# A change to a kernel

A Trainium2 kernel in raw Bass. Each change is traced through the code before it is run; then its result is given, and at the end why.

## The inputs

From the reference program:

~~~python
D_MODEL = 1024
BATCH = 1
SEQ = 512
DEPTH = 1
GRID_W = 64
NA_WIDTH = D_MODEL // 2
NA_HEADS = 8
NA_HEAD_DIM = NA_WIDTH // NA_HEADS
WIN_ROWS_MAX = 8
WIN_COLS = 16
POOL_WIDTH = D_MODEL - NA_WIDTH
POOL_WINDOWS = (2, 4, 8, 16)
POOL_GROUPS = len(POOL_WINDOWS)
POOL_GROUP_DIM = POOL_WIDTH // POOL_GROUPS
MIX_WIDTH = NA_WIDTH + POOL_WIDTH
IN_WIDTH = 3 * NA_WIDTH + POOL_WIDTH
D_FF = -(-8 * D_MODEL // (3 * 256)) * 256
EPS = 1e-6
HEAD_DIM = 64
N_HEADS = 8
N_KV_HEADS = 2
GROUP = N_HEADS // N_KV_HEADS
WINDOW = 128
BLOCK = 128
ATTN_SCALE = HEAD_DIM ** -0.5
ATTN_WIDTH = N_HEADS * HEAD_DIM
KV_WIDTH = N_KV_HEADS * HEAD_DIM
CONV_GROUPS = 8
CONV_WIDTH = CONV_GROUPS * 64
CONV_K = 3
IN_WIDTH_2 = ATTN_WIDTH + 2 * KV_WIDTH + 3 * CONV_WIDTH + 2 * D_MODEL
D_FF_2 = 2816
FFN_CONV_K = 3
NORM_EPS = 1e-5
_drawn_inputs = setup_inputs
def setup_inputs(seed=0):
    out = dict(first_inputs(seed))
    for name, value in second_inputs(seed + 1).items():
        if name != "x":
            out[name + "_2"] = value
    return out
def setup_inputs(seed=0):
    import zlib
    import numpy as np
    out = dict(_drawn_inputs(seed))
    spreads = {}
    factors = {'norm1_g': 3.579,
     'q_norm_g': 8.0,
     'k_norm_g': 8.0,
     'rpb': 5.164,
     'pool_scale': 4.05,
     'norm2_g': 3.542,
     'mix_norm_2': 3.828,
     'b_in_2': 3.375,
     'sinks_2': 64.0,
     'ffn_norm_2': 23.24,
     'final_norm_2': 7.721}
    for name, (base, spread) in spreads.items():
        noise = np.random.default_rng([zlib.crc32(name.encode()), seed]).standard_normal(out[name].shape)
        drawn = base * np.exp(spread * noise) if base else spread * noise
        out[name] = __import__('jax').numpy.asarray(drawn.astype(out[name].dtype))
    for name, factor in factors.items():
        out[name] = (out[name] * factor).astype(out[name].dtype)
    return out
~~~

## The kernel

This version passes the check below. Parts that the changes do not touch are left out, as marked.

~~~python
from contextlib import ExitStack
import concourse.bass as bass
from concourse import mybir
ALU = mybir.AluOpType
ACT = mybir.ActivationFunctionType
F32 = mybir.dt.float32
F32R = mybir.dt.float32r
AX_X = mybir.AxisListType.X
P = 128
MASKED = -1e30
def two_blocks(
    nc, x, norm1_g, w_in, q_norm_g, k_norm_g, rpb, w_pool, pool_scale, w_out, norm2_g, w_gate, w_up,
    w_down, mix_norm_2, w_in_2, b_in_2, sinks_2, conv_w_2, w_attn_branch_2, w_conv_branch_2,
    w_out_2, ffn_norm_2, w_up_2, ffn_conv_w_2, w_down_2, final_norm_2, out,
):
    T, D = x.shape[1], x.shape[2]
    KC = D // P
    NT = T // P
    F = w_gate.shape[2]
    FC = F // P
    assert (T, D, F, w_up_2.shape[2]) == (512, 1024, 2816, 2 * F)
    HALF = KC * P
    GROUPS = [(g, min(KC, FC - g)) for g in range(0, FC, KC)]
    HEADS, HD = 8, 64
    GRID = 64
    ROWS = T // GRID
    RB, CB = rpb.shape[2], rpb.shape[3]
    UNITS = 16
# ... lines 29 to 31 left out
    FFN_PANELS = FC + len(GROUPS) * D // 256
    IN2 = FFN1 + FFN_PANELS
    MIX2 = IN2 + 9
    OUT2 = MIX2 + 2 * KC
    FFN2 = OUT2 + D // 256
    PANELS = FFN2 + FFN_PANELS
    with ExitStack() as ctx:
        def sb(name, shape, dt=F32):
            return ctx.enter_context(nc.sbuf_tensor(name, shape, dt))
        def sem(name):
            return ctx.enter_context(nc.semaphore(name))
        ps = ctx.enter_context(nc.psum_tensor("ps", [P, 8, 512], F32))
# ... lines 44 to 73 left out
        mid = sb("mid", [P, 14400])
        vec_of = {}
        vec_loads = []
        V_ROWS = [0, 0, 0]
        def vector_rows(name, tile, src):
            vec_of[name] = sum(V_ROWS[:tile]) + V_ROWS[tile]
            vec_loads.append((tile, V_ROWS[tile], src))
            V_ROWS[tile] += src.shape[0]
# ... lines 82 to 88 left out
        Q_ROW = V_ROWS[0]
        V_ROWS[0] += 2
        taps = ffn_conv_w_2[0].rearrange("t (r c) -> t r c", c=P)
        FR = 2 * FC
# ... lines 93 to 95 left out
        NV = sum(V_ROWS)
        vec = sb("vec", [P, NV])
        def col(name, i=0):
            return vec[:, bass.ds(vec_of[name] + i, 1)]
# ... lines 100 to 106 left out
        PAD = 8
        U = T + 2 * PAD
# ... lines 109 to 112 left out
        BR = 256
# ... lines 114 to 123 left out
        CZ = T + 4
# ... lines 125 to 127 left out
        merged = mid[:, 0:4096]
        branch = mid[:, 4096:5120].rearrange("p (b s) -> p b s", b=2)
        gates = mid[:, 5120:6144].rearrange("p (b s) -> p b s", b=2)
# ... lines 131 to 144 left out
        mm_done = sem("mm_done")
        evacuated = sem("evacuated")
# ... lines 147 to 197 left out
        gate_done = sem("gate_done")
        mix_step = sem("mix_step")
# ... lines 200 to 213 left out
        def chunk(t, k):
            return t[:, bass.ds(k * T, T)]
        def low_of(t):
            return t.bitcast(F32)
        def bank(n, m):
            return ps[:, (2 * (n % 2) if n >= 0 else 6) + m, :]
        def static(n):
            return isinstance(n, int)
        def ffn_plan(base):
            plan, n = [], base
            for f0, nf in GROUPS:
                plan.append((n, n + nf, f0, nf))
                n += nf + D // 256
            return plan
        SPAN = UNITS + 3
        def beside(first, count, units):
            steps = [(n, m, k) for n in range(first, first + count) for m in range(2)
                     for k in range(0, KC, 2)]
            cut = [len(steps) * u // units for u in range(units + 1)]
            return [steps[a:b] for a, b in zip(cut, cut[1:])] + [[] for _ in range(SPAN - units)]
# ... lines 234 to 238 left out
        SUMS_AT = {0: (0, (0,)), 4: (1, (0,)), 5: (1, (1,)), 8: (2, (0,)), 9: (2, (1,)), 10: (2, (2,)),
                   12: (3, (0,)), 13: (3, (1,)), 14: (3, (2,)), 15: (3, (3,))}
        MEANS_AT, POOL_AT = {2: 0, 6: 1, 11: 2, 16: 3}, {4: 0, 8: 1, 13: 2, 18: 3}
        AFTER = 2
        BESIDE2 = beside(IN2 + 4, 5, SPAN) + [[] for _ in range(AFTER)]
        IN2_ORDER = (0, 1, 2, 3, 5, 7, 6, 8, 4)
        CONV_PART = {IN2 + 3: (0, 0), IN2 + 4: (1, 0), IN2 + 5: (2, 0),
                     IN2 + 6: (1, 1), IN2 + 7: (2, 1), IN2 + 8: (0, 1)}
        def ends(part):
            return [u for u, steps in enumerate(BESIDE2) for n, m, k in steps
                    if CONV_PART[n][0] == part and k == KC - 2]
        CX_END, CB_END = ends(2), [0, 0] + ends(0)
        CONV_AT = [(x + 1, x + 2, max(x + 3, y + 1), max(x + 3, y + 1) + 1) for x, y in zip(CX_END, CB_END)]
        def probs(p, u):
            return p[:, u % 4, :] if u % 4 < 2 else sq[:, u % 4 - 2, :]
        def unit1(u):
            return 2 * (u // 4) + u % 2, ((3, 0), (1, 2))[u // 2 % 2]
        def keys1(b):
            return (b - 1, b) if b else (0, 3)
        def unit2(u):
            return 2 * (u // 4) + u % 2, ((0, 1), (2, 3))[u // 2 % 2]
        assert (PANELS - 1) % 2 == 0
        Y_BANKS = (2, 4, 6, 0)
        def inner(ap):
            return ap.rearrange("p (w x) -> p w x", x=GRID)[:, :, 8:56].rearrange("p w (b c) -> p b w c", c=16)
        def border(ap):
            return ap.rearrange("p (w e c) -> p w e c", e=8, c=8)[:, :, 0:8:7, :]
        def rows_up(ap, dim):
            dims = [list(d) for d in ap.ap]
            offset = ap.offset + (ROWS - 1) * dims[dim][0]
            dims[dim][0] = -dims[dim][0]
            return bass.AP(ap.tensor, offset, dims)
        def inner_q(ap):
            return rows_up(ap[:, P:T].rearrange("p (b c w) -> p b w c", b=3, c=16), 2)
        def border_q(ap):
            return rows_up(ap[:, 0:P].rearrange("p (e c w) -> p w e c", e=2, c=8), 1)
        def by_chunk(ap):
            return ap.rearrange("p (w j c) -> p j w c", j=4, c=16)
        def twice(ap):
            return bass.AP(ap.tensor, ap.offset, [list(ap.ap[0]), [0, 2], list(ap.ap[-1])])
        block = ctx.enter_context(nc.Block())
        @block.sync
        def _(sp):
            def load_x(e):
                c = slice(e * D // 2, (e + 1) * D // 2)
                for t in range(NT):
                    sp.dma_start(x_in[:, t, c], x[0, t * P:(t + 1) * P, c]).then_inc(x_landed[e][t], 16)
            def load(n, s, srcs, chunks=KC):
                for m, src in enumerate(srcs):
                    if static(n) and (n, m) == (0, 1):
                        load_x(1)
                    if not static(n) or n >= 2:
                        sp.wait_ge(w_lo_ready, 2 * n + m - 3)
                    sp.dma_start(
                        w_stage[:, s, m * HALF:(m + 1) * HALF].rearrange("p (k c) -> p k c", c=P)[:, 0:chunks, :],
                        src.rearrange("(k p) c -> p k c", p=P)).then_inc(w_landed[s][m], 16)
            def cols(w, c):
                return w[:, bass.ds(c, P)]
            def load_pairs(n0, panels, w, c0):
                with sp.Fori(0, panels // 2) as i:
                    for j in range(2):
                        c = c0 + i * 512 + j * 256
                        load(n0 + 2 * i + j, (n0 + j) % 2, [cols(w, c), cols(w, c + P)],
                             w.shape[0] // P)
            def load_ffn(base, w_g, w_u, up0, w_d):
                for n0, nd, f0, nf in ffn_plan(base):
                    with sp.Fori(0, nf // 2) as i:
                        for j in range(2):
                            c = i * 256 + (f0 + j) * P
                            load(n0 + 2 * i + j, (n0 + j) % 2, [cols(w_g, c), cols(w_u, c + up0)])
                    load_pairs(nd, D // 256, w_d[f0 * P:(f0 + nf) * P, :], 0)
# ... lines 310 to 312 left out
            for tile, r, src in vec_loads[1:]:
                sp.dma_start(vec_rows[r:r + src.shape[0], tile, :], src).then_inc(vec_landed, 16)
            for i, g in enumerate((q_norm_g, k_norm_g)):
                for e in range(2):
                    sp.dma_start(vec_rows[Q_ROW + i:Q_ROW + i + 1, 0, e * HD:(e + 1) * HD], g)\
                      .then_inc(vec_landed, 16)
            sp.dma_start(sink[:, :], bass.AP(sinks_2.tensor, sinks_2.offset, [[0, P], [1, HEADS]]))\
              .then_inc(vec_landed, 16)
            for n in range(2, 4):
                load(IN1 + n, n % 2, [cols(w_in[0], n * 256), cols(w_in[0], n * 256 + P)])
            sp.wait_ge(bias_cleared, 1)
            run = (ROWS - 1) * CB + 16
            for c in range(16):
                for dst, shift, first in ((bias_in, c, 7), (bias_in_edge, 0, 15 - c)):
                    sp.dma_start(dst[c * ROWS:(c + 1) * ROWS, :, shift:shift + run],
                                 bass.AP(rpb.tensor, rpb.offset + first,
                                         [[CB, ROWS], [RB * CB, HEADS], [1, run]])).then_inc(bias_landed, 16)
            sp.dma_start(w_pool_sb[:, :, :], w_pool[0].rearrange("g c d -> c g d")).then_inc(pool_w_landed, 16)
            load_pairs(IN1 + 4, 4, w_in[0], 1024)
            load_pairs(OUT1, D // 256, w_out[0], 0)
            load_ffn(FFN1, w_gate[0], w_up[0], 0, w_down[0])
            for i, p in enumerate(IN2_ORDER):
                load(IN2 + i, (IN2 + i) % 2, [cols(w_in_2[0], 256 * p), cols(w_in_2[0], 256 * p + P)])
            with sp.Fori(0, KC) as i:
                c = i * P
                load(MIX2 + 2 * i, MIX2 % 2,
                     [cols(w_attn_branch_2[0], c), cols(w_conv_branch_2[0], c)], 4)
                load(MIX2 + 2 * i + 1, (MIX2 + 1) % 2,
                     [cols(w_in_2[0], c + 2304), cols(w_in_2[0], c + 2304 + D)])
            load_pairs(OUT2, D // 256, w_out_2[0], 0)
            load_ffn(FFN2, w_up_2[0], w_up_2[0], F, w_down_2[0])
            for t in range(NT):
                sp.wait_ge(y_vec, t + 1)
                sp.wait_ge(y_act, t + 1)
                sp.dma_start(out[0, t * P:(t + 1) * P, :], y_out[:, t, :]).then_inc(out_landed, 16)
            sp.wait_ge(out_landed, 16 * NT)
        @block.gpsimd
        def _(pool):
            def select(ap, in_, base, pattern, mult, cmp=ALU.is_ge, fill=MASKED):
                return pool.affine_select(out=ap, in_=in_, compare_op=cmp, fill=fill, base=base,
                                          pattern=pattern, channel_multiplier=mult)
            def low_part(n, s):
                for m in range(2):
                    pool.wait_ge(w_hi_ready, 2 * n + m + 1)
                    c = slice(m * HALF, (m + 1) * HALF)
                    pool.tensor_tensor(w_lo[:, s, c], w_stage[:, s, c], low_of(w_hi[:, s, c]),
                                       ALU.subtract).then_inc(w_lo_ready, 1)
            pool.memset(ident[:, :], 0.0).then_inc(const_step, 1)
            pool.wait_ge(const_step, 1)
            select(ident[:, :], ident[:, :], 0, [[-1, P]], 1, ALU.not_equal, 1.0).then_inc(const_step, 1)
# ... lines 363 to 409 left out
        def _(act):
            tile, r, src = vec_loads[0]
            act.dma_start(vec_rows[r:r + src.shape[0], tile, :], src).then_inc(norm1_landed, 16)
            def wait_apart(signal, value):
                act.wait_ge(signal, value)
                act.sem_inc(waits_passed, 1)
            def high_part(n, s, m):
                act.wait_ge(w_landed[s][m], 8 * n - 8 * s + 16)
                if not static(n) or n >= 2:
                    act.wait_ge(mm_done, 2 * n + m - 3)
                c = slice(m * HALF, (m + 1) * HALF)
                act.activation(w_hi[:, s, c], w_stage[:, s, c], ACT.Copy).then_inc(w_hi_ready, 1)
            def ahead(n, s, blocks=(0, 1)):
                if not static(n) or n + 2 < PANELS:
                    for m in blocks:
                        high_part(n + 2, s, m)
            def norm_chunk(r, m, par, gain):
                act.activation(chunk(h_hi, m), chunk(xT, m), ACT.Copy, scale=col(gain, m)).then_inc(x_scaled, 1)
                if r or m >= 2:
                    wait_apart(sq_added, KC * r + m - 1)
                act.activation(sq[:, par, :], chunk(xT, m), ACT.Square).then_inc(x_squared, 1)
            def norm_root(r):
                act.wait_ge(norm_summed, r + 1)
                e = 0 if r < 2 else 1
                act.activation(rms[:, :], ps[:, 4, :], ACT.Sqrt, scale=1.0 / D,
                               bias=eps[:, e:e + 1]).then_inc(norm_rooted, 1)
# ... lines 436 to 438 left out
            for m in range(KC):
                act.wait_ge(x_ready, m + 1)
                act.activation(chunk(h_hi, m), chunk(xT, m), ACT.Copy, scale=col("norm1", m)).then_inc(x_scaled, 1)
                if m < 2:
                    high_part(0, 0, m)
# ... lines 444 to 447 left out
            def qk_squares(n):
                for c in (2 * n, 2 * n + 1):
                    act.wait_ge(evacuated, c + 1)
                    if c >= 2:
                        act.wait_ge(qk_summed, c - 1)
                    act.activation(p1[:, c % 2, :], (q1 if c < 4 else k1)[:, c % 4, :],
                                   ACT.Square).then_inc(qk_squared, 1)
            act.wait_ge(eps_ready, 1)
            def qk_roots(n):
                for c in (2 * n, 2 * n + 1):
                    act.wait_ge(qk_summed, c + 1)
                    if c >= 2:
                        act.wait_ge(qk_ready, c - 1)
                    act.activation(pt1[:, c % 2, :], ps[:, 5 + c % 2, :], ACT.Sqrt,
                                   scale=1.0 if c < 4 else 1.0 / HD,
                                   bias=eps[:, 2:3] if c < 4 else eps[:, 0:1]).then_inc(qk_rooted, 1)
# ... lines 464 to 473 left out
            def exps(u, p):
                act.wait_ge(scores_read, u + 1)
                for i in range(2):
                    q = probs(p, u)[:, i * 256:(i + 1) * 256]
                    act.activation(q, q, ACT.Exp, scale=-1.0, bias=neg_max[:, u % 2, i:i + 1],
                                   accum_out=exp_sum[:, u % 2, i:i + 1]).then_inc(exp_done, 1)
            def copy_pt(u, pt):
                act.wait_ge(probs_turned, u + 1)
                if u >= 2:
                    act.wait_ge(pv_done, u - 1)
                act.activation(pt[:, u % 2, :], ps[:, 6, :], ACT.Copy).then_inc(pt_ready, 1)
            for u in range(SPAN):
# ... lines 486 to 489 left out
                if u >= 6 and u % 4 == 2:
                    a = (u - 6) // 4
                    act.wait_ge(pv_done, 4 * a + 4)
                    act.activation(inner(chunk(g_hi, a)), inner_q(ps[:, 7, :]), ACT.Copy)
                    act.activation(border(chunk(g_hi, a)), border_q(ps[:, 7, :]), ACT.Copy).then_inc(heads_hi, 1)
                for n, m, k in BESIDE1[u]:
                    if k == KC - 2:
# ... lines 497 to 502 left out
            def update_norm(n0, r, gain):
                with act.Fori(0, 2) as i:
                    for j in range(2):
                        n = n0 + 2 * i + j
                        for e in range(2):
                            m = 4 * i + 2 * j + e
                            if gain != "final":
                                ahead(n, (n0 + j) % 2, [e])
                            wait_apart(evacuated, 2 * n + e + 1)
                            if gain == "final":
                                act.activation(chunk(yT, m), chunk(xT, m), ACT.Copy, scale=col(gain, m))\
                                   .then_inc(y_scaled, 1)
                                wait_apart(sq_added, KC * r + m - 1)
                                act.activation(sq[:, e, :], chunk(xT, m), ACT.Square).then_inc(x_squared, 1)
                            else:
                                norm_chunk(r, m, e, gain)
            def ffn(base, r, second):
                done = FC if second else 0
                for gi, (n0, nd, f0, nf) in enumerate(ffn_plan(base)):
                    if gi == 0:
                        norm_root(r)
                    with act.Fori(0, nf // 2) as i:
                        for j in range(2):
# ... lines 526 to 529 left out
                            ahead(n, (n0 + j) % 2)
                            wait_apart(evacuated, 2 * n + 1)
                            if second:
                                c = f0 + j + 2 * i
                                act.activation(gate, f_in[:, j, 2:2 + T], ACT.Copy,
                                               scale=col("fconv2", c)).then_inc(f_tap_act, 1)
                                wait_apart(evacuated, 2 * n + 2)
                                act.activation(up, f_in[:, 2 + j, 2:2 + T], ACT.Copy,
                                               scale=col("fconv2", c + FC)).then_inc(f_tap_act, 1)
                                act.wait_ge(f_tap_vec, 4 * (f - FC) + 3)
                            act.activation(gate, gate, ACT.Silu).then_inc(f_silu, 1)
                            wait_apart(f_prod, f + 1)
                            act.activation(chunk(g_hi, 2 * i + j), up, ACT.Copy).then_inc(f_hi, 1)
                    if gi < len(GROUPS) - 1:
                        with act.Fori(0, 2) as i:
# ... lines 545 to 554 left out
            def add_bias(ap, n, m, b):
                act.wait_ge(evacuated, 2 * n + m + 1)
                act.activation(ap, ap, ACT.Identity, bias=col("b_in", b)).then_inc(in2_biased, 1)
            norm_root(2)
# ... lines 559 to 564 left out
            for u in range(SPAN + AFTER):
# ... lines 566 to 569 left out
                                   bias=sink[:, unit2(u)[0]:unit2(u)[0] + 1]).then_inc(sink_done, 1)
                if 2 <= u < UNITS + 2:
                    copy_pt(g - 2, pt2)
                if u >= 6 and u % 4 == 2:
                    a = (u - 6) // 4
                    act.wait_ge(pv_done, UNITS + 4 * a + 4)
                    act.activation(chunk(g_hi, a), ps[:, 7, :], ACT.Copy).then_inc(heads_hi, 1)
                for c, at in enumerate(CONV_AT):
                    if u == at[0]:
                        act.wait_ge(cz_ready, c + 1)
                        act.activation(cy[:, c % 2, :], cz[:, c % 2, 2:2 + T], ACT.Copy,
                                       scale=col("conv", 8 + c)).then_inc(tap_act, 1)
                    elif u == at[2]:
                        act.wait_ge(conv_gated, c + 1)
                        act.activation(chunk(g_hi, 4 + c), cy[:, c % 2, :], ACT.Copy).then_inc(conv_hi, 1)
                for n, m, k in BESIDE2[u]:
                    if k == KC - 2:
                        ahead(n, n % 2, [m])
                        part, half = CONV_PART[n]
                        if part == 2:
                            add_bias(cx[:, m, :], n, m, 14 + 2 * half + m)
            def gate_pair(m):
                for e in range(2):
                    wait_apart(evacuated, 2 * MIX2 + 4 * m + 3 + e)
                    act.activation(gates[:, e, :], gates[:, e, :], ACT.Sigmoid,
                                   bias=col("b_in", 18 + KC * e + m)).then_inc(gate_done, 1)
            def merged_high(m):
                act.wait_ge(mix_step, 3 * m + 3)
                act.activation(chunk(g_hi, m), chunk(merged, m), ACT.Copy).then_inc(merged_hi, 1)
            with act.Fori(0, KC - 1) as i:
                ahead(MIX2 + 2 * i, MIX2 % 2)
                gate_pair(i)
                ahead(MIX2 + 1 + 2 * i, (MIX2 + 1) % 2)
            ahead(OUT2 - 2, OUT2 % 2)
            for m in range(KC - 1):
                merged_high(m)
            gate_pair(KC - 1)
            ahead(OUT2 - 1, (OUT2 - 1) % 2)
            merged_high(KC - 1)
            update_norm(OUT2, 3, "ffn")
            ffn(FFN2, 3, True)
            act.wait_ge(norm_summed, 5)
            act.activation(rms_col[:, :], ps[:, 0, 0:NT], ACT.Sqrt, scale=1.0 / D, bias=eps[:, 1:2])\
               .then_inc(norm_rooted, 1)
            act.wait_ge(rs_ready, 5)
            for t in range(NT):
                act.wait_ge(y_turned, t + 1)
                act.activation(y_out[:, t, 0:512], ps[:, Y_BANKS[t], :], ACT.Copy, scale=rs_col[:, t:t + 1])\
                   .then_inc(y_act, 1)
        @block.vector
        def _(dve):
            def take_in(n, m, par, out):
                dve.wait_ge(mm_done, 2 * n + m + 1)
                dve.tensor_tensor(out, bank(par, m), rs[:, :], ALU.mult).then_inc(evacuated, 1)
            def add_squares(r, m, squares):
                dve.wait_ge(x_squared, KC * r + m + 1)
                if not static(m) or m:
                    dve.wait_ge(sq_added, KC * r + m)
                dve.wait_ge(sum_cleared, r + 1)
                dve.tensor_tensor(sq_sum[:, :], sq_sum[:, :], squares, ALU.add).then_inc(sq_added, 1)
            def x_low(r, m, gain):
                dve.wait_ge(x_scaled, KC * r + m + 1)
                dve.scalar_tensor_tensor(chunk(h_lo, m), chunk(xT, m), col(gain, m),
                                         low_of(chunk(h_hi, m)), ALU.mult, ALU.subtract)\
                   .then_inc(h_ready, 1)
            def norm_low(r, m, par, gain):
                x_low(r, m, gain)
                add_squares(r, m, sq[:, par, :])
            def norm_factor(r):
                dve.wait_ge(norm_rooted, r + 1)
                dve.reciprocal(rs[:, :], rms[:, :]).then_inc(rs_ready, 1)
                dve.memset(sq_sum[:, :], 0.0).then_inc(sum_cleared, 1)
                dve.wait_ge(rs_ready, r + 1)
# ... lines 643 to 645 left out
            for m in range(KC):
                dve.wait_ge(x_turned, m + 1)
                dve.tensor_copy(chunk(xT, m), ps[:, m % 4, :]).then_inc(x_ready, 1)
                if m:
                    x_low(0, m - 1, "norm1")
# ... lines 651 to 654 left out
            dve.tensor_copy(vec[:, KC:NV], ps[:, 5, KC:NV])
            dve.tensor_scalar(neg_sink[:, :], sink[:, :], -1.0, None, ALU.mult).then_inc(vec_ready, 1)
            norm_factor(0)
            dve.wait_ge(vec_ready, 1)
            def qk_take(n):
                for m in range(2):
                    c = 2 * n + m
                    if c >= 4:
                        take_in(n, m, n, k1[:, c - 4, :])
                        continue
                    dve.wait_ge(mm_done, c + 1)
                    b = bank(n or -1, m)
                    dve.tensor_tensor(inner_q(q1[:, c, :]), inner(b), inner(rs[:, :]), ALU.mult)
                    dve.tensor_tensor(border_q(q1[:, c, :]), border(b), border(rs[:, :]),
                                      ALU.mult).then_inc(evacuated, 1)
            def qk_norm(n):
                for c in (2 * n, 2 * n + 1):
                    dve.wait_ge(qk_rooted, c + 1)
                    dve.reciprocal(pt1[:, c % 2, :], pt1[:, c % 2, :]).then_inc(qk_inverted, 1)
                    dve.wait_ge(qk_inverted, c + 1)
                    x_ = (q1 if c < 4 else k1)[:, c % 4, :]
                    dve.scalar_tensor_tensor(x_, x_, col("q" if c < 4 else "k"), pt1[:, c % 2, :],
                                             ALU.mult, ALU.mult).then_inc(qk_ready, 1)
            def v_take(n):
                for m in range(2):
                    a = 2 * (n - 4) + m
                    if a >= 2:
                        dve.wait_ge(v_turned, a - 1)
                    dve.wait_ge(mm_done, 2 * n + m + 1)
                    dve.tensor_tensor(v_t[:, m, 0:T].rearrange("p (j w c) -> p j w c", j=4, c=16),
                                      by_chunk(bank(n, m)), by_chunk(rs[:, :]), ALU.mult).then_inc(evacuated, 1)
            def v_copy(a):
                dve.wait_ge(v_turned, a + 1)
                dve.tensor_copy(v1[:, :, a * P:(a + 1) * P],
                                ps[:, 6 + a % 2, :].rearrange("p (j c) -> p j c", j=4)).then_inc(v_ready, 1)
            def normalise(u, p):
# ... lines 691 to 693 left out
                if u >= UNITS:
                    dve.wait_ge(sink_done, u - UNITS + 1)
                    dve.tensor_tensor(exp_all[:, i, :], total, exp_sink[:, i, :], ALU.add).then_inc(sum_ready, 1)
                    dve.wait_ge(sum_ready, u - UNITS + 1)
                    total = exp_all[:, i, :]
# ... lines 699 to 704 left out
            def negated_scores(u, p, tables, factor, bound):
                for i, table in enumerate(tables):
                    c = slice(i * 256, (i + 1) * 256)
                    ins = dve.tensor_tensor_reduce(
                        out=probs(p, u)[:, c], in0=ps[:, 4 + u % 2, c], in1=table, scale=-factor,
                        scalar=bound, op0=ALU.add, op1=ALU.min, accum_out=neg_max[:, u % 2, i:i + 1])
                ins.then_inc(scores_read, 1)
# ... lines 712 to 742 left out
                def ends(ap):
                    return ap.rearrange("p (b x) -> p b x", x=8)[:, 0:64:63, :]
# ... lines 745 to 752 left out
            def steps_before(g):
                return sum(4 + i for i in range(g))
# ... lines 755 to 788 left out
            def update(n, e, par, m):
                dve.wait_ge(mm_done, 2 * n + e + 1)
                dve.tensor_tensor(chunk(xT, m), chunk(xT, m), bank(par, e), ALU.add).then_inc(evacuated, 1)
            def update_norm(n0, r, gain):
                with dve.Fori(0, 2) as i:
                    for j in range(2):
                        n = n0 + 2 * i + j
                        for e in range(2):
                            update(n, e, n0 + j, 4 * i + 2 * j + e)
                        for e in range(2):
                            dve.wait_ge(evacuated, 2 * n + e + 1)
                            if gain == "final":
                                add_squares(r, 4 * i + 2 * j + e, sq[:, e, :])
                            else:
                                norm_low(r, 4 * i + 2 * j + e, e, gain)
            def ffn(base, r, second):
                done = FC if second else 0
                norm_factor(r)
                for gi, (n0, nd, f0, nf) in enumerate(ffn_plan(base)):
                    with dve.Fori(0, nf // 2) as i:
                        for j in range(2):
# ... lines 810 to 814 left out
                            if second:
                                c = f0 + j + 2 * i
                                for tap in range(2):
                                    for e in range(2):
# ... lines 819 to 821 left out
                                        else:
                                            dve.wait_ge(evacuated, 2 * n + e + 1)
                                            dve.wait_ge(f_tap_act, 2 * (f - FC) + e + 1)
                                        dve.scalar_tensor_tensor(
# ... lines 826 to 829 left out
                            else:
                                dve.wait_ge(evacuated, 2 * n + 2)
                            t = f_cv if second else f_in
                            gate, up = t[:, j, 0:T], t[:, 2 + j, 0:T]
                            dve.wait_ge(f_silu, f + 1)
                            dve.tensor_tensor(up, gate, up, ALU.mult).then_inc(f_prod, 1)
                            dve.wait_ge(f_hi, f + 1)
                            dve.tensor_tensor(chunk(g_lo, 2 * i + j), up, low_of(chunk(g_hi, 2 * i + j)),
# ... lines 838 to 862 left out
            def conv_stage(c, stage):
                m, y = c % 2, cy[:, c % 2, :]
                if stage == 0:
                    dve.wait_ge(in2_biased, 6 + c + 1)
                    dve.scalar_tensor_tensor(cz[:, m, 2:2 + T], cc[:, c, :], col("b_in", 10 + c), cx[:, m, :],
                                             ALU.add, ALU.mult).then_inc(cz_ready, 1)
                elif stage == 1:
                    dve.wait_ge(cz_ready, c + 1)
                    dve.wait_ge(tap_act, c + 1)
                    for tap in range(2):
                        if tap:
                            dve.wait_ge(tap_vec, 2 * c + 1)
                        dve.scalar_tensor_tensor(y, cz[:, m, 1 - tap:1 - tap + T], col("conv", 4 * (1 - tap) + c), y,
                                                 ALU.mult, ALU.add).then_inc(tap_vec, 1)
                elif stage == 2:
                    dve.wait_ge(tap_vec, 2 * c + 2)
                    dve.wait_ge(evacuated, 2 * (IN2 + (8 if c >= 2 else 3)) + m + 1)
                    dve.scalar_tensor_tensor(y, cb[:, c, :], col("b_in", 6 + c), y, ALU.add, ALU.mult)\
                       .then_inc(conv_gated, 1)
# ... lines 882 to 887 left out
                g = UNITS + u
                if u < UNITS:
                    h, bs = unit2(u)
                    dve.wait_ge(scores_done, g + 1)
                    dve.wait_ge(probs_turned, g - 3)
                    negated_scores(g, p2, [mask2[:, int(b > 0), :] for b in bs], HD ** -0.5,
                                   neg_sink[:, h:h + 1])
                if 1 <= u <= UNITS:
                    normalise(g - 1, p2)
                if u >= 6 and u % 4 == 2:
                    a = (u - 6) // 4
                    dve.wait_ge(heads_hi, 4 + a + 1)
                    dve.tensor_tensor(chunk(g_lo, a), ps[:, 7, :], low_of(chunk(g_hi, a)), ALU.subtract)\
                       .then_inc(heads_ready, 1)
                for c, at in enumerate(CONV_AT):
                    if u in at:
                        conv_stage(c, at.index(u))
                for n, m, k in BESIDE2[u]:
                    if k == KC - 2:
                        part, half = CONV_PART[n]
                        take_in(n, m, n, (cb[:, 2 * half + m, :], cc[:, 2 * half + m, :], cx[:, m, :])[part])
            def take_branches(m):
                n = MIX2 + 2 * m
                for e in range(2):
                    dve.wait_ge(mm_done, 2 * n + e + 1)
                    dve.tensor_copy(branch[:, e, :], bank(MIX2, e)).then_inc(evacuated, 1)
            def merge(m):
                n = MIX2 + 2 * m + 1
                for e in range(2):
                    take_in(n, e, MIX2 + 1, gates[:, e, :])
                for e in range(2):
                    dve.wait_ge(gate_done, 2 * m + e + 1)
                    dve.tensor_tensor(branch[:, e, :], branch[:, e, :], gates[:, e, :], ALU.mult).then_inc(mix_step, 1)
                dve.wait_ge(mix_step, 3 * m + 2)
                dve.tensor_tensor(chunk(merged, m), branch[:, 0, :], branch[:, 1, :], ALU.add).then_inc(mix_step, 1)
                dve.wait_ge(mix_step, 3 * m + 3)
            def merged_low(m):
                dve.wait_ge(merged_hi, m + 1)
                dve.tensor_tensor(chunk(g_lo, m), chunk(merged, m), low_of(chunk(g_hi, m)), ALU.subtract)\
                   .then_inc(merged_ready, 1)
            with dve.Fori(0, KC - 1) as i:
                take_branches(i)
                merge(i)
            take_branches(KC - 1)
            for m in range(KC - 1):
                merged_low(m)
            merge(KC - 1)
            merged_low(KC - 1)
            update_norm(OUT2, 3, "ffn")
            dve.memset(f_in[:, :, 0:2], 0.0).then_inc(pads_cleared, 1)
            dve.wait_ge(pads_cleared, 3)
            ffn(FFN2, 3, True)
            dve.wait_ge(norm_rooted, 5)
            dve.reciprocal(rs_col[:, :], rms_col[:, :]).then_inc(rs_ready, 1)
            dve.wait_ge(rs_ready, 5)
            for t in range(NT):
                dve.wait_ge(y_turned, t + 1)
                dve.tensor_scalar(y_out[:, t, 512:1024], ps[:, Y_BANKS[t] + 1, :], rs_col[:, t:t + 1], None,
                                  ALU.mult).then_inc(y_vec, 1)
        @block.tensor
        def _(pe):
            def step(par, blocks, k, operands, first, last, banks=None):
                for m in blocks:
                    x_hi, x_lo = operands(m, k)
                    w = slice(m * HALF + k * P, m * HALF + (k + 1) * P)
                    wh, wl = w_hi[:, par, w], w_lo[:, par, w]
                    for i, (a, b) in enumerate(((wh, x_hi), (wh, x_lo), (wl, x_hi))):
                        ins = pe.matmul(bank(par if banks is None else banks, m), a, b,
                                        start=first and i == 0, stop=last and i == 2)
                    if last:
                        ins.then_inc(mm_done, 1)
            def open_block(n, m):
                pe.wait_ge(w_lo_ready, 2 * n + m + 1)
                if not static(n) or n >= 2:
                    pe.wait_ge(evacuated, 2 * n + m - 3)
            def of(hi, lo):
                return lambda m, k: (hi[:, k * T:(k + 1) * T], lo[:, k * T:(k + 1) * T])
            H, G = of(h_hi, h_lo), of(g_hi, g_lo)
            def panel(n, par, operands, ready=None, base=0, order=range(KC)):
                order = list(order)
                for blocks in ([(0, 1)] if ready is not None else [(0,), (1,)]):
                    for m in blocks:
                        open_block(n, m)
                    for a, k in enumerate(order):
                        if ready is not None:
                            pe.wait_ge(ready, base + k + 1)
                        step(par % 2, blocks, k, operands, a == 0, a == len(order) - 1)
            def norm_sum(r):
                pe.wait_ge(sq_added, KC * (r + 1))
                pe.matmul(ps[:, 4, :], ones[:, :], sq_sum[:, :], start=True, stop=True).then_inc(norm_summed, 1)
# ... lines 978 to 988 left out
            def qk_sum(n):
                for c in (2 * n, 2 * n + 1):
                    pe.wait_ge(qk_squared, c + 1)
                    if c >= 2:
                        pe.wait_ge(qk_rooted, c - 1)
                    pe.matmul(ps[:, 5 + c % 2, :], head_ones[:, :], p1[:, c % 2, :], start=True, stop=True)\
                      .then_inc(qk_summed, 1)
            def turn_v(a):
                pe.wait_ge(evacuated, 2 * (4 + a // 2) + a % 2 + 1)
                if a == 0:
                    pe.wait_ge(qk_rooted, 8)
                if a >= 2:
                    pe.wait_ge(v_ready, a - 1)
                for j in range(4):
                    ins = pe.transpose(ps[:, 6 + a % 2, j * P:(j + 1) * P], v_t[:, a % 2, j * P:(j + 1) * P], ident[:, :])
                ins.then_inc(v_turned, 1)
            def block(n, m):
                open_block(n, m)
                for k in range(KC):
                    step(n % 2, [m], k, H, k == 0, k == KC - 1)
# ... lines 1009 to 1042 left out
            def turn_probs(u, p):
                pe.wait_ge(probs_ready, u + 1)
                if u:
                    pe.wait_ge(pt_ready, u)
                for j in range(4):
                    ins = pe.transpose(ps[:, 6, j * P:(j + 1) * P], probs(p, u)[:, j * P:(j + 1) * P], ident[:, :])
                ins.then_inc(probs_turned, 1)
            def score_pair(u, unit, queries, keys):
                for i in range(2):
                    for e in range(2):
                        h, bs = unit((u + e) % UNITS)
                        r = slice(HD * e, HD * e + HD)
                        b = bs[i]
                        ins = pe.matmul(ps[:, 4 + e, i * 256:(i + 1) * 256], queries(r, h, b), keys(r, h, b),
                                        start=True, stop=True)
                        if i == 1:
                            ins.then_inc(scores_done, 1)
# ... lines 1060 to 1074 left out
            def beside_unit(steps):
                for n, m, k in steps:
                    if k == 0:
                        open_block(n, m)
                    for kk in (k, k + 1):
                        step(n % 2, [m], kk, H, kk == 0, kk == KC - 1)
            def keys_of1(r, h, b):
                keys = by_chunk(k1[r, h // 2, :])
                return keys[:, b - 1:b + 1] if b else keys[:, 0:4:3]
            def pool_matmul(u):
                if u in POOL_AT:
                    g = POOL_AT[u]
                    pe.wait_ge(pool_in, g + 1)
                    pe.matmul(ps[:, g, :], w_pool_sb[:, g, :], u_pad[:, g % 2, PAD:PAD + T], start=True,
                              stop=True).then_inc(pool_mm, 1)
# ... lines 1090 to 1115 left out
            def panels(n0, pairs, operands, order=None, first=0):
                order = list(order or range(KC))
                with pe.Fori(first, pairs) as i:
                    for j in range(2):
                        panel(n0 + 2 * i + j, n0 + j, operands, order=order)
# ... lines 1121 to 1133 left out
            def ffn(base, r, done):
                for gi, (n0, nd, f0, nf) in enumerate(ffn_plan(base)):
                    if gi == 0:
                        panel(n0, n0, H, h_ready, KC * r)
                        norm_sum(r)
                        panel(n0 + 1, n0 + 1, H)
                    panels(n0, nf // 2, H, first=0 if gi else 1)
                    panel(nd, nd, G, f_ready, done + f0, range(nf))
                    panel(nd + 1, nd + 1, G, order=range(nf))
                    panels(nd, 2, G, range(nf), first=1)
# ... lines 1144 to 1155 left out
            ins.then_inc(v_turned, 1)
            pe.wait_ge(k2_ready, 1)
            def keys_of2(r, h, b):
                keys = k2[r, 0 if h // 4 == h % 2 else 1, :]
                return keys[:, (b - 1) * P:(b + 1) * P] if b else twice(keys[:, 0:P])
            for u in range(0, SPAN + 1, 2):
                g = UNITS + u
                if u < UNITS:
                    pe.wait_ge(scores_read, g)
                    score_pair(g, unit2, lambda r, h, b: q2[r, h // 2, b * P:(b + 1) * P], keys_of2)
                if u == 2:
                    pe.wait_ge(v_ready, 5)
                if u >= 4:
                    value_pair(g - 4, unit2, pt2, lambda h, j: v2[:, j, h // 4 * HD:(h // 4 + 1) * HD],
                               lambda b: (b - 1, b))
                if 2 <= u < UNITS + 2:
                    turn_probs(g - 2, p2)
                beside_unit(BESIDE2[u])
                if 2 <= u < UNITS + 2:
                    turn_probs(g - 1, p2)
                beside_unit(BESIDE2[u + 1])
            def branches(n):
                for m in range(2):
                    if static(n):
                        pe.wait_ge((heads_ready, conv_ready)[m], (8, 4)[m])
                    open_block(n, m)
                    for k in range(4):
                        step(MIX2 % 2, [m], k, lambda m, k: G(m, 4 * m + k), k == 0, k == 3)
            branches(MIX2)
            panel(MIX2 + 1, MIX2 + 1, H)
            with pe.Fori(1, KC) as i:
                branches(MIX2 + 2 * i)
                panel(MIX2 + 2 * i + 1, MIX2 + 1, H)
            panel(OUT2, OUT2, G, merged_ready)
            panel(OUT2 + 1, OUT2 + 1, G)
            panels(OUT2, 2, G, first=1)
            ffn(FFN2, 3, FC)
            def turn_y(t, k):
                return pe.transpose(ps[:, Y_BANKS[t] + k // 4, (k % 4) * P:(k % 4 + 1) * P],
                                    yT[:, k * T + t * P:k * T + (t + 1) * P], ident[:, :])
            pe.wait_ge(evacuated, 2 * PANELS - 2)
            for k in range(KC):
                pe.wait_ge(y_scaled, k + 1)
                for t in range(NT - 1):
                    ins = turn_y(t, k)
                    if k == KC - 1:
                        ins.then_inc(y_turned, 1)
            pe.wait_ge(evacuated, 2 * PANELS)
            pe.wait_ge(sq_added, 5 * KC)
            for t in range(NT):
                ins = pe.matmul(ps[:, 0, t:t + 1], sq_sum[:, t * P:(t + 1) * P], ones[:, 0:1], start=True, stop=True)
            ins.then_inc(norm_summed, 1)
            pe.wait_ge(norm_rooted, 5)
# ... lines 1209 to 1211 left out
_INS = ["x", "norm1_g", "w_in", "q_norm_g", "k_norm_g", "rpb", "w_pool", "pool_scale", "w_out", "norm2_g",
# ... lines 1213 to 1215 left out
def kernel(**inputs):
# ... lines 1217 to 1221 left out
    for name in _INS:
        a = np.ascontiguousarray(inputs[name])
        arrays["in_" + name] = a
        args.append(nc.dram_tensor("in_" + name, a.shape, mybir.dt.from_np(a.dtype), kind="ExternalInput").ap())
    shape = inputs["x"].shape
    args.append(nc.dram_tensor("out_0", shape, F32, kind="ExternalOutput").ap())
# ... lines 1228 to 1231 left out
~~~

## The check

Each version is built for the chip and then run in the instruction-level simulator with its race detector on. The run must end, and the outputs must be finite and agree with the reference within bounds. A version can fail by a data race, a semaphore race, a deadlock, NaN or inf, wrong values, a read of memory that it has not written, or a refusal by the build. The simulator fills memory that was never written with NaN and refuses most reads of bytes that still belong to an earlier tile. The race detector takes semaphore waits and drains, with what follows from them, as order. Queue order serves between TensorE's matmuls and transposes, except in the row-tile case below; on another engine it does not order a compute instruction's write after an earlier compute instruction's read, whatever the distance. It also counts as data races, when nothing orders them, two engines on one PSUM bank and 32-partition quadrant, reads included; two matmuls from different row tiles of one tiling mode into one bank and quadrant; and two Pool instructions in which different Q7 cores both read or both write the same 16 partitions, the cores being counted from each operand's start partition. A wait on an engine's compute instruction covers its earlier compute instructions. Most reads of SBUF or PSUM bytes last written under another tensor's name are refused, padding included.

## Change 1, to the kernel above

~~~diff
--- before.py
+++ after.py
@@ -333,12 +333,15 @@
             load_ffn(FFN1, w_gate[0], w_up[0], 0, w_down[0])
             for i, p in enumerate(IN2_ORDER):
                 load(IN2 + i, (IN2 + i) % 2, [cols(w_in_2[0], 256 * p), cols(w_in_2[0], 256 * p + P)])
-            with sp.Fori(0, KC) as i:
-                c = i * P
-                load(MIX2 + 2 * i, MIX2 % 2,
-                     [cols(w_attn_branch_2[0], c), cols(w_conv_branch_2[0], c)], 4)
-                load(MIX2 + 2 * i + 1, (MIX2 + 1) % 2,
-                     [cols(w_in_2[0], c + 2304), cols(w_in_2[0], c + 2304 + D)])
+            def load_branches(n, s, c):
+                load(n, s, [cols(w_attn_branch_2[0], c), cols(w_conv_branch_2[0], c)], 4)
+            def load_gates(n, s, c):
+                load(n, s, [cols(w_in_2[0], c + 2304), cols(w_in_2[0], c + 2304 + D)])
+            load_gates(MIX2, MIX2 % 2, 0)
+            load_branches(MIX2 + 1, (MIX2 + 1) % 2, 0)
+            with sp.Fori(1, KC) as i:
+                load_branches(MIX2 + 2 * i, MIX2 % 2, i * P)
+                load_gates(MIX2 + 2 * i + 1, (MIX2 + 1) % 2, i * P)
             load_pairs(OUT2, D // 256, w_out_2[0], 0)
             load_ffn(FFN2, w_up_2[0], w_up_2[0], F, w_down_2[0])
             for t in range(NT):
@@ -588,15 +591,18 @@
                         part, half = CONV_PART[n]
                         if part == 2:
                             add_bias(cx[:, m, :], n, m, 14 + 2 * half + m)
-            def gate_pair(m):
+            def gate_pair(m, behind=2):
                 for e in range(2):
-                    wait_apart(evacuated, 2 * MIX2 + 4 * m + 3 + e)
+                    wait_apart(evacuated, 2 * MIX2 + 4 * m + behind + 1 + e)
                     act.activation(gates[:, e, :], gates[:, e, :], ACT.Sigmoid,
                                    bias=col("b_in", 18 + KC * e + m)).then_inc(gate_done, 1)
             def merged_high(m):
                 act.wait_ge(mix_step, 3 * m + 3)
                 act.activation(chunk(g_hi, m), chunk(merged, m), ACT.Copy).then_inc(merged_hi, 1)
-            with act.Fori(0, KC - 1) as i:
+            ahead(MIX2, MIX2 % 2)
+            gate_pair(0, 0)
+            ahead(MIX2 + 1, (MIX2 + 1) % 2)
+            with act.Fori(1, KC - 1) as i:
                 ahead(MIX2 + 2 * i, MIX2 % 2)
                 gate_pair(i)
                 ahead(MIX2 + 1 + 2 * i, (MIX2 + 1) % 2)
@@ -906,15 +912,14 @@
                     if k == KC - 2:
                         part, half = CONV_PART[n]
                         take_in(n, m, n, (cb[:, 2 * half + m, :], cc[:, 2 * half + m, :], cx[:, m, :])[part])
-            def take_branches(m):
-                n = MIX2 + 2 * m
+            def take_branches(n, par):
                 for e in range(2):
                     dve.wait_ge(mm_done, 2 * n + e + 1)
-                    dve.tensor_copy(branch[:, e, :], bank(MIX2, e)).then_inc(evacuated, 1)
+                    dve.tensor_copy(branch[:, e, :], bank(par, e)).then_inc(evacuated, 1)
+            def take_gates(n, par):
+                for e in range(2):
+                    take_in(n, e, par, gates[:, e, :])
             def merge(m):
-                n = MIX2 + 2 * m + 1
-                for e in range(2):
-                    take_in(n, e, MIX2 + 1, gates[:, e, :])
                 for e in range(2):
                     dve.wait_ge(gate_done, 2 * m + e + 1)
                     dve.tensor_tensor(branch[:, e, :], branch[:, e, :], gates[:, e, :], ALU.mult).then_inc(mix_step, 1)
@@ -925,12 +930,17 @@
                 dve.wait_ge(merged_hi, m + 1)
                 dve.tensor_tensor(chunk(g_lo, m), chunk(merged, m), low_of(chunk(g_hi, m)), ALU.subtract)\
                    .then_inc(merged_ready, 1)
-            with dve.Fori(0, KC - 1) as i:
-                take_branches(i)
+            take_gates(MIX2, MIX2)
+            take_branches(MIX2 + 1, MIX2 + 1)
+            merge(0)
+            with dve.Fori(1, KC - 1) as i:
+                take_branches(MIX2 + 2 * i, MIX2)
+                take_gates(MIX2 + 2 * i + 1, MIX2 + 1)
                 merge(i)
-            take_branches(KC - 1)
+            take_branches(OUT2 - 2, OUT2 - 2)
             for m in range(KC - 1):
                 merged_low(m)
+            take_gates(OUT2 - 1, OUT2 - 1)
             merge(KC - 1)
             merged_low(KC - 1)
             update_norm(OUT2, 3, "ffn")
@@ -1174,17 +1184,17 @@
                 if 2 <= u < UNITS + 2:
                     turn_probs(g - 1, p2)
                 beside_unit(BESIDE2[u + 1])
-            def branches(n):
+            def branches(n, par):
                 for m in range(2):
                     if static(n):
                         pe.wait_ge((heads_ready, conv_ready)[m], (8, 4)[m])
                     open_block(n, m)
                     for k in range(4):
-                        step(MIX2 % 2, [m], k, lambda m, k: G(m, 4 * m + k), k == 0, k == 3)
-            branches(MIX2)
-            panel(MIX2 + 1, MIX2 + 1, H)
+                        step(par % 2, [m], k, lambda m, k: G(m, 4 * m + k), k == 0, k == 3)
+            panel(MIX2, MIX2, H)
+            branches(MIX2 + 1, MIX2 + 1)
             with pe.Fori(1, KC) as i:
-                branches(MIX2 + 2 * i)
+                branches(MIX2 + 2 * i, MIX2)
                 panel(MIX2 + 2 * i + 1, MIX2 + 1, H)
             panel(OUT2, OUT2, G, merged_ready)
             panel(OUT2 + 1, OUT2 + 1, G)
~~~

### Trace

1. Hunks in the diff's order.
 - sync: the MIX2 and MIX2+1 loads are peeled and swapped. The gate columns go to the first slot and the 4-chunk branch weights to the second. The loop starts at 1.
 - scalar: `gate_pair` gains `behind`. The first pair is peeled with `gate_pair(0, 0)`, between the two `ahead` calls. The loop starts at 1.
 - vector helpers: `take_branches(n, par)` and `take_gates(n, par)`. `merge` no longer takes the gates itself.
 - vector calls: for pair 0 the gates are taken first, then the branches, then `merge(0)`. Later pairs take branches, then gates, then merge.
 - tensor: `branches(n, par)`. Panel MIX2 uses H and `branches(MIX2 + 1, MIX2 + 1)` follows.

2. Numbers. FFN_PANELS = 22 + 3*4 = 34. MIX2 to OUT2 is 16 panels, OUT2 to FFN2 is 4, and IN2 to MIX2 is 9. The assert makes PANELS odd, so FFN2, OUT2 and MIX2 are odd and IN2 is even. IN1's start is in left-out lines. With 0 for it and 8 + 4 panels before FFN1, IN2 = 46, MIX2 = 55, OUT2 = 71 and PANELS = 109. The differences used below do not depend on that choice. Panel 55 uses slot 1 and banks 2, 3; panel 56 uses slot 0 and banks 0, 1.

3. Sync loads. Do the semaphores still count? Each panel increments `w_landed[s][m]` once per half. For panel 55, `8 * n - 8 * s + 16` is 448 = 28*16, and slot 1 has held 28 panels (1, 3, ..., 55). The wait `w_lo_ready, 2 * n + m - 3` is per panel and unchanged. Panel 56 now writes 4 of the 8 chunks in each half of slot 0. The rest holds panel 54's weights, so `high_part` copies bytes that were written, and the branch steps use only k 0 to 3. The last trip, i = 7, loads panels 69 and 70 as before.

4. Tensor queue, panel 55. `open_block(55, m)` waits for `w_lo_ready` 111 + m and `evacuated` 107 + m. The latter are the takes of panel 53, the previous user of banks 2, 3. H is `h_hi`/`h_lo`, next rewritten in `update_norm(OUT2, ...)`. Panel 56 has a static n, so the waits for `heads_ready` 8 and `conv_ready` 4 stay ahead of the first G read. `open_block(56, m)` waits for `evacuated` 109 + m, panel 54's takes, which free banks 0, 1. Panel 57 waits for 111 + m and panel 58 for 113 + m. Those values belong to panels 55 and 56, so the banks are protected.

5. Can this deadlock? ACT's `ahead(55)` waits for `mm_done` 111 and 112, which panel 55 gives without needing heads or conv. `gate_pair(0, 0)` waits for `evacuated` 2*55 + 0 + 1 + e = 111, 112, which `take_gates(55)` gives. `ahead(56)` waits for `mm_done` 113, 114. PE gives these after `conv_ready` 4, which DVE's loop has to reach before `take_gates`, and ACT's `conv_hi` comes from its own earlier loop. The chain is acyclic.

6. Do the gates now land on bytes still in use? `gates` is `mid[:, 5120:6144]`, and the second block's other tiles in `mid` are laid out in left-out lines. The write formerly followed a PE wait on `conv_ready` 4; now it follows only `mm_done` 111, 112. By its last trip DVE has waited for `heads_hi` 8, hence `pv_done` 32, which covers PE's attention reads. CX_END is [5, 7, 13, 15] and CB_END is [0, 0, 17, 18], so CONV_AT for c = 3 is (16, 17, 19, 20). Stage 3 of c = 3 at u = 20 is thus the last user of `cy[:, 1]`, if its left-out body reads it. Whether `cy` overlaps `gates` is not shown, so nothing is concluded here.

7. Does `merge(0)` read finished branch data? The DVE stream for pair 0 is now:
 - `take_gates(55)`: `evacuated` 111, 112.
 - `take_branches(56)`: wait `mm_done` 113, `tensor_copy(branch[:, 0, :], ...)` giving `evacuated` 113; wait `mm_done` 114, copy `branch[:, 1, :]` giving 114.
 - `merge(0)`: `dve.wait_ge(gate_done, 2 * m + e + 1)`, so `gate_done` 1, then `tensor_tensor(branch[:, 0, :], branch[:, 0, :], gates[:, 0, :])`; then `gate_done` 2 and the same for e = 1.

 What does `gate_done` 1, 2 imply? ACT raised them after `evacuated` 111 and 112, the gate takes. It waited for neither 113 nor 114, so its sigmoids may finish before the branch copies start.

8. Does some other wait order the copy before the multiply? `mm_done` 113 and 114 come from PE's `branches(56)`, whose waits reach `evacuated` 109 and 110, `heads_ready` 8, `conv_ready` 4 and `w_lo_ready` 113, 114. None of these depends on `evacuated` 113 or 114. `w_lo_ready` 114 comes from weights alone. The first `mix_step` wait in `merge(0)` stands after both multiplies. So a DVE write of `branch` is followed by a DVE read of it (and a write over it) with no wait covering the writer.

9. Is queue order enough there? The Trainium skill's VectorE page says that the pipeline drain between two operations does not make a read after a write on the same engine safe, and reports stale tails measured without a semaphore. The check counts semaphore waits and drains as order; queue order serves only TensorE. The kernel itself uses such waits, for example `dve.wait_ge(evacuated, 2 * n + e + 1)` in `update_norm` and `dve.wait_ge(mix_step, 3 * m + 2)` in `merge`. In the old order the branch takes were 111, 112 and the gates 113, 114. ACT's wait for 113 then covered the branch copies, and `gate_done` carried that back. The swap removes that cover.

10. Later pairs. In trip i = 1, branches of 57 give 115, 116 and gates of 58 give 117, 118. `gate_pair(1)` waits for 110 + 4 + 3 = 117 and 118, so the branch copies are covered. The last pair takes panel 69 (139, 140) and panel 70 (141, 142), and `gate_pair(7)` waits for 141, 142. Only pair 0 is exposed. The rewrite of `branch` in trip 1 follows `mix_step` 3, waited for at the end of `merge(0)`.

11. Forecast. Loads, banks, counts and progress hold, and the possible overlap of `gates` in `mid` stays open. The certain fault is in `merge(0)`: it reads `branch[:, 0, :]` and `branch[:, 1, :]` behind `gate_done`, which no longer follows the copies of panel MIX2+1. These accesses are unordered on every schedule, so the race detector should report a data race in SBUF.

Verdict before the run: it fails with a data race (chance of passing: 4 in 100).

### Result

The version failed with a data race.

~~~text
RaceCondition: Single-core race (core 0)
READ(mid) without proper synchronization with prior op WRITE(mid) which is DVE instruction #555, but this READ is only synchronized with DVE instructions through #553.
Prior Instruction I-4476 : DVE TensorCopy wait:S[mm_done]>=113 out=[dt.float32@mid_set+4096:[[14400, 128], [1, 512]]] in=[dt.float32@ps_set:[[4096, 128], [1, 512]]]  update:S[evacuated]++1
Current Instruction I-4480 : DVE TensorTensor wait:S[gate_done]>=1 out=[dt.float32@mid_set+4096:[[14400, 128], [1, 512]]] in=[dt.float32@mid_set+4096:[[14400, 128], [1, 512]], dt.float32@mid_set+5120:[[14400, 128], [1, 512]]] op=AluOpType.mult  update:S[mix_step]++1
~~~

## Trying a fix

Steps 7 to 9 found this fault. I-4476 is `take_branches` copying `branch[:, 0, :]` (`mid` column 4096) behind `mm_done` 113; I-4480 is the first multiply of `merge(0)`, whose `gate_done` 1 covers only the gate take, #553, not #555. DVE must wait for `evacuated` 114, covering both copies.

~~~diff
--- before.py
+++ after.py
@@ -933,4 +933,5 @@
             take_gates(MIX2, MIX2)
             take_branches(MIX2 + 1, MIX2 + 1)
+            dve.wait_ge(evacuated, 2 * MIX2 + 4)
             merge(0)
             with dve.Fori(1, KC - 1) as i:
~~~

With MIX2 = 55 the wait is for 114, which the second branch copy raises, so both multiplies follow both copies. The copies stand ahead of it in the DVE queue and no count changes, so it cannot deadlock; later pairs are covered by `gate_done`. The open risk is a hidden overlap of `gates` with earlier tiles in `mid`, but the gate takes came before the reported read without a message, so that is unlikely. Chance of passing: 92 in 100.

The patched version passed the check.

The run confirms that the wait for 114 orders both copies ahead of the multiplies; it shows nothing of a chip, where the patched version was not run. The patch cures the fault and keeps the swap of pair 0. Of the two copies the first multiply needs only 113, yet it now waits for the second copy too, as it did before change 1 through `gate_done`. The printed lines show no other place to mend.

## Why change 1 failed

The deciding rule is the check's: queue order on DVE does not order a read after a write; a semaphore wait or a drain must. Before the change the branches were taken first, so ACT's wait for the first gate take covered both copies.

Harm on a chip is unclear, not run. The VectorE page calls such a read unsafe after the DRAIN, but reports that one intervening DVE op removed the staleness; here the other copy, or the first multiply, stands between each write and its read.

The trace in hindsight. Steps 7 and 8 decided it, and their conclusion holds. One remark in step 8 is wrong: `w_lo_ready` 114 does not come from weights alone, since `high_part` for panel 56 also waits for `mm_done` 110; that still does not depend on `evacuated` 113 or 114. Steps 4 and 5 place the wait for `conv_ready` 4 too early: in `branches` it stands only ahead of m = 1, so the G reads of m = 0 and `mm_done` 113 follow `heads_ready` 8 without it. The reads of m = 0 are of chunks 0 to 3, so nothing else changes. The message's `mm_done` 113 confirms panel 56, and the copy's input at `ps` offset 0 confirms bank 0, so the base assumed in step 2 gave the right numbers. Step 9 leaves out the same page's remark that one intervening DVE op removes the stale read, which bears on a chip only. Step 6 rested on left-out layout lines and left open whether `gates` overlaps live bytes of `mid`. The patched version keeps that early gate take and passed, so the simulator found no race there; this settles nothing about a chip.

To carry over. When two producers on one engine other than TensorE are swapped, check which one the other engine's returning semaphore now follows: a wait that covered both may cover only the first, leaving a same-engine read after write with queue order alone.
